# A change to a kernel

A Trainium2 kernel in raw Bass. Each change is traced through the code before it is run; then its result is given, and at the end why.

## The inputs

From the reference program:

~~~python
D_MODEL = 1024
BATCH = 1
SEQ = 1024
DEPTH = 1
DN_HEADS = 8
DN_HEAD_DIM = 64
DN_WIDTH = DN_HEADS * DN_HEAD_DIM
DN_CONV = 3
DN_CHUNK = 64
ATT_GROUPS = ((128, 1), (512, 4), (2048, 16))
N_GROUPS = 3
ATT_HEADS_PER_GROUP = 8
ATT_HEAD_DIM = 64
ATT_HEADS = N_GROUPS * ATT_HEADS_PER_GROUP
ATT_WIDTH = ATT_HEADS * ATT_HEAD_DIM
ATT_OUT_WIDTH = ATT_HEADS_PER_GROUP * ATT_HEAD_DIM
ATT_BLOCK = 64
ALIBI_MAX = 8.0
D_FF = 2816
FFN_CONV = 3
IN_PROJ_SIZES = (3 * DN_WIDTH, DN_WIDTH, 2 * DN_HEADS, 2 * DN_HEADS,
                 ATT_WIDTH, ATT_WIDTH, ATT_WIDTH, D_MODEL, D_MODEL)
D_IN_PROJ = 3 * DN_WIDTH + DN_WIDTH + 4 * DN_HEADS + 3 * ATT_WIDTH + 2 * D_MODEL
EPS = 1e-6
NEG_INF = -1e30
PLE_DIM = 256
NORM_EPS = 1e-6
S5_WIDTH = 512
S5_GROUP = 16
S5_GROUPS = S5_WIDTH // S5_GROUP
S5_STATE = 64
S5_DT_MIN = 1e-3
S5_DT_MAX = 1e-1
LRU_WIDTH = 1280
LRU_HEADS = 10
LRU_HEAD_DIM = LRU_WIDTH // LRU_HEADS
LRU_C = 8.0
CONV_WIDTH = 4
_drawn_inputs = setup_inputs
def setup_inputs(seed=0):
    out = dict(first_inputs(seed))
    for name, value in second_inputs(seed + 1).items():
        if name != "x":
            out[name + "_2"] = value
    return out
def setup_inputs(seed=0):
    import zlib
    import numpy as np
    out = dict(_drawn_inputs(seed))
    spreads = {}
    factors = {'attn_q_norm_w': 8.0,
     'attn_k_norm_w': 8.0,
     's5_a_re_2': 200.0,
     'lru_b_a_2': 50.268,
     'lru_b_x_2': 30.011,
     's5_a_im_2': 36.632,
     's5_log_dt_2': 39.192,
     's5_b_re_2': 49.44,
     's5_b_im_2': 50.256,
     's5_c_re_2': 50.496,
     's5_c_im_2': 49.784}
    for name, (base, spread) in spreads.items():
        noise = np.random.default_rng([zlib.crc32(name.encode()), seed]).standard_normal(out[name].shape)
        drawn = base * np.exp(spread * noise) if base else spread * noise
        out[name] = __import__('jax').numpy.asarray(drawn.astype(out[name].dtype))
    for name, factor in factors.items():
        out[name] = (out[name] * factor).astype(out[name].dtype)
    return out
~~~

## The kernel

This version passes the check below. Parts that the changes do not touch are left out, as marked.

~~~python
from contextlib import ExitStack
import numpy as np
import concourse.bass as bass
from concourse import mybir
F32 = mybir.dt.float32
F32R = mybir.dt.float32r
ALU = mybir.AluOpType
ACT = mybir.ActivationFunctionType
AXX = mybir.AxisListType.X
ds = bass.ds
P = 128
T = 1024
H = T // 2
# ... lines 14 to 19 left out
NT = 8
FT = 22
KB = 1024
DENSE = [
# ... lines 24 to 26 left out
    ("attnout", 4, [4, 4]),
# ... lines 28 to 47 left out
        for other, count, tiles in DENSE:
# ... lines 49 to 57 left out
        per = len([i for i in range(body) if i % 2 == self.slot])
# ... lines 59 to 63 left out
        self.row = it * body + pos
# ... lines 65 to 68 left out
def last_block(name):
    n = 0
    for other, count, tiles in DENSE:
        n += count * len(tiles)
        if other == name:
            return n
# ... lines 75 to 113 left out
    same = (i % 2) == (j % 2)
# ... lines 115 to 126 left out
def program(nc, a, out):
    with ExitStack() as ctx:
# ... lines 129 to 131 left out
        def once(name):
            first.append(nc.alloc_semaphore(name))
            return first[-1]
        slab = ctx.enter_context(nc.sbuf_tensor("slab", [P, 207 * KB // 4], F32))
        base = nc.lookup_mloc(slab).addr
        def at(name, kb, shape, dt=F32):
            assert kb * KB + int(np.prod(shape[1:])) * 4 <= 207 * KB, name
            return nc.alloc_sbuf_tensor_at(name, shape, dt, offset=base + int(kb * KB))
# ... lines 140 to 155 left out
        IDENT, ONES, BLK = con("ident"), con("ones"), con("blk")
        DP = [ctx.enter_context(nc.psum_tensor(f"DP{i}", [P, T], F32)) for i in range(2)]
        B45 = ctx.enter_context(nc.psum_tensor("B45", [P, T], F32))
        B67 = ctx.enter_context(nc.psum_tensor("B67", [P, T], F32))
# ... lines 160 to 162 left out
        mm_done = sem("mm_done")
# ... lines 164 to 171 left out
        def load(sp, b, src, row=None):
# ... lines 173 to 211 left out
        def product(pe, b, hi, lo, tiles=None, within=None):
            pe.wait_ge(w_split, b.n + 1)
            pe.wait_ge(psum_free[b.slot], b.loads - 1)
            for k in range(b.kt):
# ... lines 216 to 219 left out
                for w, x, one, end in ((WH, hi, k == 0, False), (WH, lo, False, False),
                                       (WL, hi, False, k == b.kt - 1)):
                    for half in range(2):
                        mm = pe.matmul(DP[b.slot][:, half * H:half * H + H], w[b.slot][:, k, :],
                                       x[:, k, half * H:half * H + H], start=one, stop=end)
            mm.then_inc(mm_done, 1)
        part_ready = sem("part_ready")
        part_read = sem("part_read")
        def product_into(pe, b, dst, k0, kt, hi, lo):
            for k in range(kt):
                for w, x, one, end in ((WH, hi, k == 0, False), (WH, lo, False, False),
                                       (WL, hi, False, k == kt - 1)):
                    for half in range(2):
                        mm = pe.matmul(dst[:, half * H:half * H + H], w[b.slot][:, k0 + k, :],
                                       x[:, k, half * H:half * H + H], start=one, stop=end)
            return mm
# ... lines 236 to 253 left out
        SQ = [at(f"SQ{i}", S0 + 4 * i, [P, T]) for i in range(2)]
# ... lines 255 to 273 left out
        def norm_pe(pe, c):
            for k in range(KD):
                pe.wait_ge(sq_ready, c.nt + k + 1)
                for half in range(2):
                    mm = pe.matmul(B67[:, half * H:half * H + H], ONES, SQ[k % 2][:, half * H:half * H + H],
                                   start=(k == 0), stop=(k == KD - 1))
                mm.then_inc(sq_used, 1)
# ... lines 281 to 300 left out
        VZ = at("VZ", S0 + 16, [P, 10, 2, P])
        SS = [at(f"SS{i}", S0 + 26 + 2 * i, [P, 2, 256]) for i in range(2)]
        PP = [at(f"PP{i}", S0 + 30 + 2 * i, [P, 2, 256]) for i in range(2)]
        PTS = [at(f"PTS{i}", S0 + 34 + 2 * i, [P, 4, P]) for i in range(2)]
# ... lines 305 to 310 left out
        BANK = [x[:, i * H:i * H + H] for x in (DP[0], DP[1], B45, B67) for i in range(2)]
        SPS, PTP, PVP, SUMS = BANK[4:6], BANK[6], BANK[7][:, 0:P], BANK[7][:, 256:256 + 4 * NT]
        bias_in = once("bias_in")
        rkb_ready, qa_ready, kraw_ready, vr_ready, asq_ready, sums_done, art_ready, rkt_ready, spread_ready, kz_done = (
            once(n) for n in ("rkb_ready", "qa_ready", "kraw_ready", "vr_ready", "asq_ready", "sums_done", "art_ready",
                              "rkt_ready", "spread_ready", "kz_done"))
        vt_ready, vn_ready, sb_ready = once("vt_ready"), once("vn_ready"), once("sb_ready")
        s_ready, s_read, mx_ready, nm_ready, p_ready, pt_ready, pt_evac, pv_ready, pv_evac = (once(n) for n in (
# ... lines 319 to 350 left out
        SEL = at("SEL", S0 + 44, [8, NPAIR, P])
# ... lines 352 to 354 left out
        sel_in = once("sel_in")
        st_t, st_evac, st_step, st_sub, st_exp, st_w = (once(n) for n in (
            "st_t", "st_evac", "st_step", "st_sub", "st_exp", "st_w"))
        wb_ready, wb_used, og_sum, gb_done = (once(n) for n in (
# ... lines 359 to 361 left out
        PAIRS = [B45, B67]
        def attn_pe(pe):
# ... lines 364 to 384 left out
            def values(i, t):
# ... lines 386 to 394 left out
                for h in range(2):
                    for c, (v, _) in enumerate(chunks):
                        n = h * len(chunks) + c
                        mm = pe.matmul(PVP, VZ[:, v, h, :], PTS[t % 2][:, n, :], start=(n == 0),
                                       stop=(n == 2 * len(chunks) - 1))
                mm.then_inc(pv_ready, 1)
# ... lines 401 to 405 left out
            def square_sums(i, pos):
# ... lines 407 to 410 left out
                for t in range(NT):
                    o = 16 * pos + 2 * t
                    sq = ASQ[:, P * t:P * t + P] if pos else att_tokens(i % NG, t)(ASQ[:, :])
                    mm = pe.matmul(SUMS[:, o:o + 2], sq, BLK[:, 0:P:64], start=True, stop=True)
                mm.then_inc(sums_done, 1)
# ... lines 416 to 458 left out
            def spread_w(n):
# ... lines 460 to 466 left out
                for half in range(2):
                    mm = pe.matmul(PAIRS[n % 2][:, half * H:half * H + H], SEL[:, p, :],
                                   STM[g][:, half * H:half * H + H], start=True, stop=True)
                mm.then_inc(wb_ready, 1)
# ... lines 471 to 484 left out
        def attn_act(act):
# ... lines 486 to 511 left out
            def spread_v(i):
# ... lines 513 to 516 left out
                for h in range(2):
                    o = slice(64 * h, 64 * h + 64)
# ... lines 519 to 534 left out
            def take_k(i):
# ... lines 536 to 539 left out
                for h in range(2):
                    r = slice(64 * h, 64 * h + 64)
# ... lines 542 to 611 left out
        def attn_dve(dve):
# ... lines 613 to 647 left out
            def scale_k(i):
                b = att_block(i, 1)
                dve.wait_ge(spread_ready, i + 1)
                for h in range(2):
                    r = slice(64 * h, 64 * h + 64)
# ... lines 653 to 725 left out
                pool.wait_ge(wb_used, NG * p + g + 1)
                if g == 2:
                    pool.wait_ge(og_sum, 2 * p + 1)
                pool.tensor_tensor(OG[0][:, p, :], OG[0][:, p, :], OG[g][:, p, :], ALU.add).then_inc(og_sum, 1)
        SG = [at(f"SG{i}", S0 + 4 * i, [P, T]) for i in range(2)]
        sg_ready, sg_used, mx_done = sem("sg_ready"), sem("sg_used"), sem("mx_done")
        def mix_pe(pe, name):
            with pe.Fori(0, 8) as m:
                product(pe, Block(name, m, 0), XH, XL)
                product(pe, Block(name, m, 1), YH, YL)
        def mix_act(act, name, done):
            with act.Fori(0, 8) as m:
                b = Block(name, m, 0)
                act.wait_ge(mm_done, b.n + 1)
                act.wait_ge(sg_used, m + done)
                act.activation(SG[0][:, :], DP[b.slot][:, :], ACT.Sigmoid).then_inc(sg_ready, 1)
                act.wait_ge(sg_ready, m + (done + 1))
                act.sem_inc(psum_free[b.slot], 1)
        def mix_dve(dve, name, done, add, first):
            with dve.Fori(0, 8) as m:
                b = Block(name, m, 1)
                dve.wait_ge(mm_done, b.n + 1)
                dve.wait_ge(sg_ready, m + (done + 1))
                o = MX[:, ds(m, 1), :].rearrange("p a n -> p (a n)")
                if add:
                    dve.tensor_tensor(SG[1][:, :], SG[0][:, :], DP[b.slot][:, :], ALU.mult).then_inc(sg_used, 1)
                    dve.wait_ge(sg_used, m + (done + 1))
                    dve.tensor_tensor(o, o, SG[1][:, :], ALU.add).then_inc(mx_done, 1)
                else:
                    dve.tensor_tensor(o, SG[0][:, :], DP[b.slot][:, :], ALU.mult).then_inc(sg_used, 1)
                    dve.wait_ge(sg_used, m + (done + 1))
# ... lines 757 to 763 stand in the diff
        XX = [[at(f"XX{v}{e}", 120 + 4 * v + 2 * e, [P, 2, 2, P]) for e in range(2)] for v in range(2)]
        YY = [[at(f"YY{v}{e}", S0 + 38 + 4 * v + 2 * e, [P, 2, 2, P]) for e in range(2)] for v in range(2)]
        CM, SB = at("CM", S0, [P, 6, 2, 64]), at("SB", S0 + 3, [P, 2, P])
        CUM, ABN = at("CUM", S0 + 4, [P, 5, 2, NT, 8]), at("ABN", S0 + 6.5, [P, NT, 48])
        RB = [at(f"RB{e}", S0 + 8 + 2 * e, [P, 2, 2, P]) for e in range(2)]
        PM = [at(f"PM{e}", S0 + 12 + e, [P, 2, 2, 64]) for e in range(2)]
        TMP, V1, V2, OQ = (at(n, S0 + 14 + i, [P, 2, 2, 64]) for i, n in enumerate(("TMP", "V1", "V2", "OQ")))
        KN = at("KN", S0 + 18, [P, NT, P])
        VB = at("VB", S0 + 22, [P, 2, NT, P])
        OD, OSQ = at("OD", S0 + 30, [P, NT, P]), at("OSQ", S0 + 34, [P, NT, P])
        PSC = at("PSC", S0 + 46, [P, 3, 2, NT, 2])
        RK = [at(f"RK{i}", S0 + 46.375 + 0.125 * i, [P, 2, NT, 2]) for i in range(2)]
        EGT = at("EGT", S0 + 46.625, [P, 2 * NT, NPAIR])
        SS16 = at("SS16", S0 + 46.875, [P, 2 * NT])
        VT, CVT = at("VT", 116, [P, T]), at("CVT", 124, [P, T])
        DSQ = at("DSQ", S0 + 38, [P, T])
        mx_dram = nc.dram_tensor("mx_dram", [P, KD, T], F32, kind="Internal").ap()
        AB = at("AB", 96, [48, T])
        AB1, AB2 = at("AB1", 100, [16, T]), at("AB2", 104, [16, T])
        NEA = at("NEA", 108, [16, 1])
        PT_X, PT_U, PT_E = BANK[0:2], BANK[2:4], BANK[4:6]
        PT_V, PT_S = BANK[6], BANK[7]
        cm_in, mx_out = once("cm_in"), once("mx_out")
        mx_in = [once(f"mx_in{i}") for i in range(4)]
        ab_set, ab_act, ab_dve, abt, abn_ready, cum_ps, cum_act, cum_dve = (once(n) for n in (
# ... lines 789 to 796 stand in the diff
        lp_ready, lpm_ready, lxt_ready, lx_ready, lu_ready, ly_ready = ([once(f"{n}{e}") for e in range(2)] for n in (
            "lp_ready", "lpm_ready", "lxt_ready", "lx_ready", "lu_ready", "ly_ready"))
        ks_ready, qs_ready, tmp_ready, oq_ready, v_ps, v1_ready, v2_ready, ds_ready, qkv_ready, st_ready, oqs_ready, \
            o_done = (once(n) for n in ("ks_ready", "qs_ready", "tmp_ready", "oq_ready", "v_ps", "v1_ready", "v2_ready",
                                        "ds_ready", "qkv_ready", "st_ready", "oqs_ready", "o_done"))
        o_sq, o_red, o_w, o_root, o_scale, o_norm, o_turned, oa_done = (once(n) for n in (
            "o_sq", "o_red", "o_w", "o_root", "o_scale", "o_norm", "o_turned", "oa_done"))
        NL = 6
        NGRP = NPAIR * NT
        def grp(n):
            return n // NT, n % NT, n % 2, n // 2 % 2
        def chunk(s, d):
            return 7 - s if d else s
        def toks(s, d):
            return slice(P * chunk(s, d), P * chunk(s, d) + P)
        def updates(n):
            return n // NT * 7 + n % NT
        def twice(v):
            return v.rearrange("p (a k) -> p a k", a=1).broadcast_to([P, 2, P])
        def part(x, l, t):
            return x.rearrange("p (m t b) -> p t m b", t=2, b=2 << l)[:, t]
        def halves(y, l):
            b = 2 << l
            whole = y[:, :, :, :]
            row = whole.ap[0]
            return bass.AP(whole.tensor, whole.offset + b, ap=[[row[0], row[1]], [2 * P - b, 2], [2 * b, P // b], [1, b]])
        def beta(p):
            return ABN[:, :, 32:48].rearrange("p c (d h) -> p d c h", d=2)[:, :, :, 2 * p:2 * p + 2]
        def mx_spill(sp, m):
            sp.wait_ge(gb_done, m + 1)
            sp.dma_start(mx_dram[:, m, :], GB[m][:, :]).then_inc(mx_out, 16)
        def mx_fill(sp):
            sp.wait_ge(mx_out, 128)
            sp.wait_ge(qkv_ready, NGRP - 2)
            sp.dma_start(MX[:, 0:2, :], mx_dram[:, 0:2, :]).then_inc(mx_in[0], 16)
            for e in range(2):
                sp.wait_ge(lu_ready[e], 16 * NL)
            sp.dma_start(MX[:, 4:6, :], mx_dram[:, 4:6, :]).then_inc(mx_in[2], 16)
            sp.dma_start(MX[:, 6:8, :], mx_dram[:, 6:8, :]).then_inc(mx_in[3], 16)
            sp.wait_ge(qkv_ready, NGRP)
            sp.dma_start(MX[:, 2:4, :], mx_dram[:, 2:4, :]).then_inc(mx_in[1], 16)
        def out_block(m):
            return Block("attnout", m // 2, m % 2)
        def attnout_pe(pe):
            def ab_turn(k):
                if k == 2:
                    pe.wait_ge(ab_act, 5)
                    pe.wait_ge(ab_dve, 2)
                    for c in range(NT):
                        tr = pe.transpose(B45[:, 48 * c:48 * c + 48], AB[:, P * c:P * c + P], IDENT[0:48, 0:48])
                    tr.then_inc(abt, 1)
            def cum_sums(k):
                if k == 2:
                    pe.wait_ge(abn_ready, 1)
                    for kind in range(2):
                        for d in range(2):
                            o = H + (2 * kind + d) * 64
                            mm = pe.matmul(B45[:, o:o + 64].rearrange("p (c h) -> p c h", h=8),
                                           con("ones") if kind else con("tri", d, P), ABN[:, :, 8 * d:8 * d + 8],
                                           start=True, stop=True)
                    mm.then_inc(cum_ps, 1)
# ... lines 858 to 871 left out
        def attnout_dve(dve):
            dve.wait_ge(og_sum, 2 * NPAIR)
            dve.memset(AB[:, :], 0.0).then_inc(ab_set, 1)
            for m in range(8):
# ... lines 876 to 886 left out
                if m == 5:
# ... lines 888 to 894 left out
                    for h in range(2):
                        r = slice(64 * h, 64 * h + 64)
                        dve.tensor_copy(EGT[r, :, :], CUM[r, 3].rearrange("p d c (q h) -> p h (d c) q", h=2)[:, h]
                                        ).then_inc(cum_dve, 1)
        def delta_pe(pe):
            def scan1(n):
# ... lines 901 to 903 left out
                else:
                    pe.wait_ge(st_zero, p + 1)
                    pe.wait_ge(vb_ready, p + 1)
                for d in range(2):
                    mm = pe.matmul(PT_S[:, P * d:P * d + P], KQ[:, 0, toks(s, d)], SB[:, d, :], start=True, stop=True)
                mm.then_inc(ks_ready, 1)
                if n:
                    pe.wait_ge(o_done, n)
                for d in range(2):
                    mm = pe.matmul(PT_V[:, P * d:P * d + P], KQ[:, 1, toks(s, d)], SB[:, d, :], start=True, stop=True)
                mm.then_inc(qs_ready, 1)
            def scan2(n):
# ... lines 916 to 918 left out
                pe.wait_ge(oq_ready, n + 1)
                for d in range(2):
                    for h in range(2):
                        o = 256 + P * d + 64 * h
                        mm = pe.matmul(PT_V[:, o:o + 64], YY[v][e][:, d, h, :], TMP[:, d, h, :], start=True, stop=True)
                mm.then_inc(v_ps, 1)
            def scan3(n):
                p, s, e, v = grp(n)
                if s < 7:
                    pe.wait_ge(v2_ready, updates(n) + 1)
                    for d in range(2):
                        mm = pe.matmul(PT_S[:, 256 + P * d:256 + P * d + P], KN[:, chunk(s, d), :],
                                       V2[:, d].rearrange("p h n -> p (h n)"), start=True, stop=True)
                    mm.then_inc(ds_ready, 1)
                pe.wait_ge(v1_ready, n + 1)
                for d in range(2):
                    for h in range(2):
                        o = P * d + 64 * h
                        mm = pe.matmul(PT_V[:, o:o + 64], DQ[v][e][:, d, h, 1, :], V1[:, d, h, :], start=True, stop=True)
                mm.then_inc(qkv_ready, 1)
            def spread_g(n):
                p, s, e, v = grp(n)
                pe.wait_ge(rb_ready, n + 1)
                if n >= 2:
                    pe.wait_ge(y0_ready, n - 1)
                else:
                    pe.wait_ge(cum_dve, 4)
                for d in range(2):
                    mm = pe.matmul(PT_E[e][:, 256 * d:256 * d + 256], ONES, RB[e][:, d].rearrange("p h n -> p (h n)"),
                                   start=True, stop=True)
                mm.then_inc(r_ready, 1)
            def gram(n, d):
                p, s, e, v = grp(n)
# ... lines 952 to 964 stand in the diff
                pe.wait_ge(dec_ready, 2 * n + 2)
                for d in range(2):
                    for h in range(2):
                        o = P * (2 * d + h)
                        tr = pe.transpose(PT_E[e][:, o:o + P], DQ[v][e][:, d, h, 0, :], IDENT)
                tr.then_inc(a_turned, 1)
            def turn_x0(n):
                p, s, e, v = grp(n)
                pe.wait_ge(x0_ready, n + 1)
                for d in range(2):
                    for h in range(2):
                        o = P * (2 * d + h)
                        tr = pe.transpose(PT_E[e][:, o:o + P], XX[v][e][:, d, h, :], IDENT)
                tr.then_inc(x_turned, 1)
            def times_a(n, l):
                p, s, e, v = grp(n)
                if l == 0:
                    pe.wait_ge(y0_ready, n + 1)
                if n // 2 * NL + l:
                    pe.wait_ge(ly_ready[e], n // 2 * NL + l)
                for d in range(2):
                    for h in range(2):
                        o = 64 * (2 * d + h)
                        mm = pe.matmul(PT_U[e][:, o:o + 64].rearrange("p (m b) -> p m b", b=2 << l),
                                       AA[v][e][:, d, h, :], part(YY[v][e][:, d, h, :], l, 1 - d), start=True, stop=True)
                mm.then_inc(lp_ready[e], 1)
            def turn_y(n, l):
                p, s, e, v = grp(n)
                if n // 2 * 5 + l > 1:
                    pe.wait_ge(lx_ready[e], n // 2 * 5 + l - 1)
                for d in range(2):
                    for h in range(2):
                        o = P * (2 * d + h)
                        tr = pe.transpose(PT_X[e][:, o:o + P], YY[v][e][:, d, h, :], IDENT)
                tr.then_inc(lxt_ready[e], 1)
            def times_x(n, l):
# ... lines 1001 to 1004 left out
                for d in range(2):
                    for h in range(2):
                        o = 256 + 64 * (2 * d + h)
                        mm = pe.matmul(PT_U[e][:, o:o + 64], XX[v][e][:, d, h, :], PM[e][:, d, h, :],
                                       start=True, stop=True)
                mm.then_inc(lu_ready[e], 1)
# ... lines 1011 to 1017 left out
            def square_sums(p, i):
                pe.wait_ge(dsq_ready, 2 * p + i + 1)
                pe.wait_ge(kn_ready, p + 1)
                if i:
                    pe.wait_ge(rt_ready, 2 * p + 1)
                for c in range(NT):
                    o = 16 * i + 2 * c
                    mm = pe.matmul(PT_S[:, o:o + 2], DSQ[:, P * c:P * c + P], BLK[:, 0:P:64], start=True, stop=True)
                mm.then_inc(ss_ready, 1)
# ... lines 1027 to 1029 left out
                    if p and k == 1:
                        scan1(a)
                    if p < NPAIR and k == 2:
                        spread_g(NT * p)
                    if p and k == 3:
                        scan2(a)
                    if p < NPAIR and k == 4:
                        spread_g(NT * p + 1)
                    if p and k == 5:
                        scan3(a)
                    if p and k == 7:
                        scan1(b)
                return hook
            def scans_last(p):
                b = NT * p - 1
                def hook(k):
                    if p and k == 1:
                        scan2(b)
                    if p and k == 3:
                        scan3(b)
                    if k == 6:
                        pe.wait_ge(cv_silu, 3 * p + 1)
                        if p:
                            pe.wait_ge(o_done, NT * p)
                        for c in range(NT):
                            tr = pe.transpose(B67[:, P * c:P * c + P], KQ[:, 0, P * c:P * c + P], IDENT)
                        tr.then_inc(k_turned, 1)
                return hook
            def during_v(p):
                def hook(k):
                    if k == 1:
                        square_sums(p, 0)
                    if k == 5:
                        gram(NT * p, 0)
                        gram(NT * p + 1, 0)
                    if k == 7:
                        square_sums(p, 1)
                return hook
            def during_z(p):
                def hook(k):
                    if p and k == 0:
                        turn_o(p - 1)
                    if k == 2:
                        gram(NT * p, 1)
                        gram(NT * p + 1, 1)
                    if k == 4:
                        turn_a(NT * p)
                    if k == 5:
                        turn_a(NT * p + 1)
                    if k == 7:
                        pe.wait_ge(cv_silu, 3 * p + 3)
                        if p:
                            pe.wait_ge(oa_done, p)
                        else:
                            pe.wait_ge(rt_ready, 2)
                        for c in range(NT):
                            tr = pe.transpose(B67[:, P * c:P * c + P], VT[:, P * c:P * c + P], IDENT)
                        tr.then_inc(v_turned, 1)
                return hook
            def between(p, m, q):
                if m:
                    a = NT * p + 2 * m - 2
                    if q == 0:
                        scan1(a)
                    if q == 1:
                        scan2(a)
                    if q == 2:
                        scan3(a)
                    if q == 3:
                        scan1(a + 1)
                    if q == 4:
                        scan2(a + 1)
                    if q == 5:
                        scan3(a + 1)
                if m < 3:
                    n = NT * p + 2 * m + 2
                    if q == 0:
                        spread_g(n)
                    if q == 1:
                        spread_g(n + 1)
                    if q == 3:
                        gram(n, 0)
                    if q == 4:
                        gram(n + 1, 0)
                    if q == 5:
                        gram(n, 1)
                    if q == 6:
                        gram(n + 1, 1)
                    if q == 7:
                        turn_a(n)
                    if q == 8:
                        turn_a(n + 1)
                    if q == 10:
                        turn_x0(n)
                    if q == 11:
                        turn_x0(n + 1)
            for p in range(NPAIR):
                if p:
                    for e in range(2):
                        pe.wait_ge(lx_ready[e], 5 * 4 * p)
                product(pe, Block("dn", p, 0), XH, XL, within=scans_first(p))
                if p:
                    for e in range(2):
                        pe.wait_ge(ly_ready[e], NL * 4 * p)
                product(pe, Block("dn", p, 1), XH, XL, within=scans_last(p))
                product(pe, Block("dn", p, 2), XH, XL, within=during_v(p))
                product(pe, Block("dn", p, 3), XH, XL, within=during_z(p))
                turn_x0(NT * p)
                turn_x0(NT * p + 1)
                freed(pe, Block("dn", p, 2))
                freed(pe, Block("dn", p, 3))
                pe.wait_ge(cm_in, 16)
                for m in range(4):
                    a = NT * p + 2 * m
                    for l in range(NL):
                        times_a(a, l)
                        times_a(a + 1, l)
                        if l:
                            turn_y(a, l)
                            turn_y(a + 1, l)
                        between(p, m, 2 * l)
                        times_x(a, l)
                        times_x(a + 1, l)
                        between(p, m, 2 * l + 1)
            for e in range(2):
# ... lines 1155 to 1178 left out
        def delta_act(act):
# ... lines 1180 to 1200 left out
            def exponential(n):
                e = n % 2
                act.wait_ge(ex_ready, n + 1)
                act.activation(RB[e][:, :, :, :], RB[e][:, :, :, :], ACT.Exp).then_inc(e_ready, 1)
            def take_a(n):
                p, s, e, v = grp(n)
                act.wait_ge(a_turned, n + 1)
                for d in range(2):
                    for h in range(2):
                        o = P * (2 * d + h)
                        cp = act.activation(AA[v][e][:, d, h, :], PT_E[e][:, o:o + P], ACT.Copy,
                                            scale=PSC[:, 0, d, chunk(s, d), h:h + 1])
                cp.then_inc(aa_ready, 1)
            def take_y0(n):
                p, s, e, v = grp(n)
                act.wait_ge(x_turned, n + 1)
                act.activation(YY[v][e][:, :, :, :].rearrange("p d h n -> p (d h n)"), PT_E[e], ACT.Copy).then_inc(
# ... lines 1218 to 1223 left out
            def conv_mid(p, pos):
                b, i = Block("dn", p, pos), (1, 0, 2)[pos]
                act.wait_ge(mm_done, b.n + 1)
                if 3 * p + pos:
                    act.wait_ge(cv_silu, 3 * p + pos)
# ... lines 1229 to 1232 left out
            def conv_silu(p, pos):
                act.wait_ge(cv_dve, 6 * p + 2 * pos + 2)
                dst = (KQ[:, 0, :], KQ[:, 1, :], VT[:, :])[pos]
                act.activation(dst, CVT[:, :], ACT.Silu).then_inc(cv_silu, 1)
                if pos < 2:
                    act.wait_ge(cv_silu, 3 * p + pos + 1)
                    if 2 * p + pos:
                        act.wait_ge(ss_ready, 2 * p + pos)
                    act.activation(DSQ[:, :], dst, ACT.Square).then_inc(dsq_ready, 1)
            def root(p, i):
                act.wait_ge(ss_ready, 2 * p + i + 1)
                act.activation(RK[p % 2][:, i].rearrange("p c h -> p (c h)"), PT_S[:, 16 * i:16 * i + 16], ACT.Sqrt,
                               bias=EPS).then_inc(rt_ready, 1)
            def o_square(p):
                act.wait_ge(o_done, NT * p + NT)
                act.activation(OSQ[:, :, :], OD[:, :, :], ACT.Square).then_inc(o_sq, 1)
            def o_roots(p):
                act.wait_ge(o_w, 2 * p + 2)
                act.activation(SS16[:, :], SS16[:, :], ACT.Sqrt, bias=EPS).then_inc(o_root, 1)
            def between(p, m, q):
                if m:
                    a = NT * p + 2 * m - 2
                    if q == 0:
                        scale_qs(a)
                    if q == 1:
                        values(a)
                    if q == 3:
                        scale_qs(a + 1)
                    if q == 4:
                        values(a + 1)
                if m < 3:
                    n = NT * p + 2 * m + 2
                    if q == 2:
                        exponential(n)
                    if q == 4:
                        exponential(n + 1)
                    if q == 7:
                        take_a(n)
                    if q == 8:
                        take_a(n + 1)
                    if q == 10:
                        take_y0(n)
                    if q == 11:
                        take_y0(n + 1)
            for p in range(NPAIR):
                a, b = NT * p - 2, NT * p - 1
                if p:
                    scale_qs(a)
                exponential(NT * p)
                if p:
                    values(a)
                exponential(NT * p + 1)
                if p:
                    scale_qs(b)
                conv_mid(p, 0)
                if p:
                    values(b)
                conv_silu(p, 0)
                if p:
                    o_square(p - 1)
                act.wait_ge(k_turned, p + 1)
                act.activation(KN[:, :, :].rearrange("p c n -> p (c n)"), B67[:, :], ACT.Copy).then_inc(kn_ready, 1)
                conv_mid(p, 1)
                root(p, 0)
                if p:
                    o_roots(p - 1)
                conv_silu(p, 1)
                conv_mid(p, 2)
                root(p, 1)
                conv_silu(p, 2)
                take_a(NT * p)
                take_a(NT * p + 1)
                z = Block("dn", p, 3)
                act.wait_ge(mm_done, z.n + 1)
                act.activation(OA[:, p, :], DP[z.slot][:, :], ACT.Silu).then_inc(z_ready, 1)
                act.wait_ge(z_ready, p + 1)
                act.sem_inc(psum_free[z.slot], 1)
                take_y0(NT * p)
                take_y0(NT * p + 1)
                for m in range(4):
                    a = NT * p + 2 * m
                    for l in range(NL):
                        if l:
                            take_x(a, l)
                            take_x(a + 1, l)
                        between(p, m, 2 * l)
                        between(p, m, 2 * l + 1)
            for n in (NGRP - 2, NGRP - 1):
                scale_qs(n)
                values(n)
            o_square(NPAIR - 1)
            o_roots(NPAIR - 1)
        def delta_dve(dve):
            def exponents(n):
                p, s, e, v = grp(n)
                dve.wait_ge(r_ready, n + 1)
                for d in range(2):
                    for h in range(2):
                        o, i = 256 * d + P * h, 2 * p + h
                        x = dve.scalar_tensor_tensor(out=RB[e][:, d, h, :], in0=PT_E[e][:, o:o + P],
                                                     scalar=CUM[:, 0, d, chunk(s, d), i:i + 1], in1=con("mneg", d, P),
                                                     op0=ALU.subtract, op1=ALU.add)
                x.then_inc(ex_ready, 1)
            def decayed(n, d):
                p, s, e, v = grp(n)
                dve.wait_ge(g_ready, 2 * n + d + 1)
                dve.wait_ge(e_ready, n + 1)
                for h in range(2):
                    x = dve.scalar_tensor_tensor(out=DQ[v][e][:, d, h], in0=PT_E[e][:, 256 * h:256 * h + 256].rearrange(
                                                     "p (a n) -> p a n", a=2),
                                                 scalar=RK[p % 2][:, 0, chunk(s, d), h:h + 1],
                                                 in1=twice(RB[e][:, d, h, :]), op0=ALU.mult, op1=ALU.mult)
                x.then_inc(dec_ready, 1)
            def residual(n):
                p, s, e, v = grp(n)
                dve.wait_ge(ks_ready, n + 1)
                for d in range(2):
                    for h in range(2):
                        o, c = P * d + 64 * h, chunk(s, d)
                        x = dve.scalar_tensor_tensor(out=TMP[:, d, h, :], in0=PT_S[:, o:o + 64],
                                                     scalar=PSC[:, 1, d, c, h:h + 1],
                                                     in1=VB[:, d, c, 64 * h:64 * h + 64], op0=ALU.mult, op1=ALU.add)
                x.then_inc(tmp_ready, 1)
            def update(n):
                p, s, e, v = grp(n)
                dve.wait_ge(ds_ready, updates(n) + 1)
                for d in range(2):
                    for h in range(2):
                        r, o = slice(64 * h, 64 * h + 64), 256 + P * d + 64 * h
                        x = SB[r, d, 64 * h:64 * h + 64]
                        c = NT * d + chunk(s, d)
                        x = dve.scalar_tensor_tensor(out=x, in0=x, scalar=EGT[r, c, p:p + 1], in1=PT_S[r, o:o + 64],
                                                     op0=ALU.mult, op1=ALU.add)
                x.then_inc(st_ready, 1)
            def outputs(n):
                p, s, e, v = grp(n)
                dve.wait_ge(qkv_ready, n + 1)
                if s < 4:
                    dve.wait_ge(oq_ready, n + 1)
                else:
                    dve.wait_ge(oqs_ready, 4 * p + s - 3)
                for d in range(2):
                    x = dve.tensor_tensor(OD[:, chunk(s, d), :], PT_V[:, P * d:P * d + P],
# ... lines 1376 to 1424 left out
                dve.scalar_tensor_tensor(out=OA[:, p, :], in0=B67[:, :], scalar=col("dnw"), in1=OA[:, p, :],
                                         op0=ALU.mult, op1=ALU.mult).then_inc(oa_done, 1)
            def inverse_root(p, i):
                dve.wait_ge(rt_ready, 2 * p + i + 1)
                r = RK[p % 2][:, i].rearrange("p c h -> p (c h)")
                dve.reciprocal(r, r).then_inc(rk_ready, 1)
                dve.wait_ge(rk_ready, 2 * p + i + 1)
            def between(p, m, q):
                if m:
                    a = NT * p + 2 * m - 2
                    if q == 0:
                        residual(a)
                    if q == 2:
                        update(a)
                        outputs(a)
                    if q == 3:
                        residual(a + 1)
                    if q == 5:
                        update(a + 1)
                        outputs(a + 1)
                if m < 3:
                    n = NT * p + 2 * m + 2
                    if q == 1:
                        exponents(n)
                    if q == 3:
                        exponents(n + 1)
                    if q == 4:
                        decayed(n, 0)
                    if q == 5:
                        decayed(n + 1, 0)
                    if q == 6:
# ... lines 1456 to 1464 stand in the diff
                    residual(a)
                exponents(NT * p)
                if p:
                    update(a)
                    outputs(a)
                exponents(NT * p + 1)
                if p:
                    residual(b)
                taps(p, 0)
                if p:
# ... lines 1475 to 1485 stand in the diff
                inverse_root(p, 0)
                rk = RK[p % 2][:, 0].rearrange("p (d c) h -> p d c h", d=1).broadcast_to([P, 2, NT, 2])
                dve.tensor_tensor(PSC[:, 0], beta(p), rk, ALU.mult)
                for i in (1, 2):
                    dve.tensor_tensor(PSC[:, i], CUM[:, i, :, :, 2 * p:2 * p + 2], rk, ALU.mult)
                if p:
                    o_scaled(p - 1)
                decayed(NT * p, 0)
                decayed(NT * p + 1, 0)
                if p:
                    o_out(p - 1)
                taps(p, 2)
                inverse_root(p, 1)
                decayed(NT * p, 1)
                decayed(NT * p + 1, 1)
                dve.wait_ge(v_turned, p + 1)
                for d in range(2):
                    x = dve.tensor_tensor(VB[:, d].rearrange("p c (h n) -> p c h n", h=2),
                                          B67[:, :].rearrange("p (c h n) -> p c h n", c=NT, h=2),
                                          beta(p)[:, d].rearrange("p c (h k) -> p c h k", k=1).broadcast_to(
                                              [P, NT, 2, 64]), ALU.mult)
                x.then_inc(vb_ready, 1)
                dve.wait_ge(vb_ready, p + 1)
                dve.wait_ge(st_zero, p + 1)
                for m in range(4):
                    a = NT * p + 2 * m
                    for l in range(NL):
                        masked(a, l)
                        masked(a + 1, l)
                        between(p, m, 2 * l)
                        corrected(a, l)
# ... lines 1517 to 1527 left out
        def delta_pool(pool):
            def spread(n):
                p, s, e, v = grp(n)
                if n >= 2:
                    pool.wait_ge(dec_ready, 2 * n - 2)
# ... lines 1533 to 1560 left out
            pool.wait_ge(mm_done, last_block("attnout"))
# ... lines 1562 to 1606 left out
        def plain_pe(pe, name, hi, lo, tiles=None):
# ... lines 1608 to 1713 left out
        BZ = at("BZ", 8, [P, 2, NP5, 16])
# ... lines 1715 to 1730 left out
        s5p_in, pr_chain, pr_dt, pr_angle, pr_act, pr_xb, pr_ca, pr_kl, pr_ep = (once(n) for n in (
            "s5p_in", "pr_chain", "pr_dt", "pr_angle", "pr_act", "pr_xb", "pr_ca", "pr_kl", "pr_ep"))
        pr_w1t, pr_w1, pr_kps, pr_ks, pr_zero, pr_out = (once(n) for n in (
            "pr_w1t", "pr_w1", "pr_kps", "pr_ks", "pr_zero", "pr_out"))
        HALF = [x[:, i * H:i * H + H] for x in BANKS for i in range(2)]
# ... lines 1736 to 1771 left out
        def prep_pe(pe):
# ... lines 1773 to 1782 left out
            for n in range(8):
                g = n % 2
                r = slice(64 * g, 64 * g + 64)
                for i in range(4):
                    t = 4 * (n // 2) + i
                    for ri in range(2):
                        mm = pe.matmul(HALF[n][0:16, P * i:P * i + P], BZ[r, ri, t, :],
                                       KL[r, ri, t].rearrange("p j c -> p (j c)"), start=(ri == 0), stop=(ri == 1))
                mm.then_inc(pr_kps, 1)
# ... lines 1792 to 1896 left out
        with nc.Block() as block:
            @block.sync
            def _(sp):
# ... lines 1900 to 1934 left out
                sp.wait_ge(mm_done, last_block("mixa"))
# ... lines 1936 to 1970 left out
            def _(act):
# ... lines 1972 to 1981 left out
                mx_split(act, None, 0, MX, last_block("mixa"))
# ... lines 1983 to 2030 left out
        SV = [at(f"SV{i}", S0 + 32.5 + 4 * i, [P, 2, 4, P]) for i in range(2)]
# ... lines 2032 to 2035 left out
        WS = [at(f"WS{i}", 70 + 4 * i, [P, 2, 4, P]) for i in range(2)]
# ... lines 2037 to 2077 left out
        def s5_pe(pe):
# ... lines 2079 to 2098 left out
            for b in range(4):
                pe.wait_ge(ws_in[b % 2], 16 * (b // 2 + 1))
                for ri in range(2):
                    for i in range(4):
                        for g in range(2):
                            mm = pe.matmul(HALF[2 * b + ri][64 * g:64 * g + 64, P * i:P * i + P],
                                           WS[b % 2][:, ri, i, 64 * g:64 * g + 64], U5[:, 2 * (4 * b + i) + g, :],
                                           start=True, stop=True)
                mm.then_inc(p_ps, 1)
# ... lines 2108 to 2113 left out
            for b in range(4):
# ... lines 2115 to 2117 left out
                for g in range(2):
                    r = slice(64 * g, 64 * g + 64)
                    for i in range(4):
# ... lines 2121 to 2123 left out
                        mm = pe.matmul(o, SV[b % 2][r, 1, i, :], WS[b % 2][r, 1, i, :], start=False, stop=True)
                mm.then_inc(y_ps, 1)
# ... lines 2126 to 2135 left out
        def s5_act(act):
# ... lines 2137 to 2182 left out
            act.wait_ge(mm_done, last_block("glu"))
# ... lines 2184 to 2258 left out
        def s5_pool(pool):
# ... lines 2260 to 2272 left out
            for p in range(NPAIR):
                pool.wait_ge(yh_ready, 8 + p + 1)
                pool.wait_ge(mm_done, last_block("glu"))
# ... lines 2276 to 2348 left out
        def lru_act(act):
# ... lines 2350 to 2358 left out
            act.wait_ge(mm_done, last_block("mixs"))
# ... lines 2360 to 2480 left out
        def lru_pool(pool):
            pool.wait_ge(mm_done, last_block("mixs"))
# ... lines 2483 to 2532 left out
        def end_act(act):
            act.wait_ge(mm_done, last_block("lru"))
# ... lines 2535 to 2544 left out
            mx_split(act, None, KD, MX, last_block("gatel"))
# ... lines 2546 to 2698 left out
    arrays.update(cst=cst, bias=bias, levels=levels, sel=sel)
# ... lines 2700 to 2771 left out
~~~

## The check

Each version is built for the chip and then run in the instruction-level simulator with its race detector on. The run must end, and the outputs must be finite and agree with the reference within bounds. A version can fail by a data race, a semaphore race, a deadlock, NaN or inf, wrong values, a read of memory that it has not written, or a refusal by the build. The simulator fills memory that was never written with NaN and refuses most reads of bytes that still belong to an earlier tile.

## Change 1, to the kernel above

~~~diff
--- before.py
+++ after.py
@@ -757,7 +757,7 @@
                     dve.sem_inc(mx_done, 1)
                 dve.wait_ge(mx_done, m + (done + 1))
                 dve.sem_inc(psum_free[b.slot], 1)
-        KQ, KZ = at("KQ", 64, [P, 2, T]), at("KZ", 72, [P, 2, T])
+        KQ = at("KQ", 64, [P, 2, T])
         OA = at("OA", 80, [P, NPAIR, T])
         DQ = [[at(f"DQ{v}{e}", 96 + 8 * v + 4 * e, [P, 2, 2, 2, P]) for e in range(2)] for v in range(2)]
         AA = [[at(f"AA{v}{e}", 112 + 4 * v + 2 * e, [P, 2, 2, P]) for e in range(2)] for v in range(2)]
@@ -789,8 +789,8 @@
             "ab_set", "ab_act", "ab_dve", "abt", "abn_ready", "cum_ps", "cum_act", "cum_dve"))
         cv_mid, cv_dve, cv_silu, dsq_ready, ss_ready, rt_ready, rk_ready, z_ready = (once(n) for n in (
             "cv_mid", "cv_dve", "cv_silu", "dsq_ready", "ss_ready", "rt_ready", "rk_ready", "z_ready"))
-        kz_ready, k_turned, kn_ready, v_turned, vb_ready, st_zero = (once(n) for n in (
-            "kz_ready", "k_turned", "kn_ready", "v_turned", "vb_ready", "st_zero"))
+        k_turned, kn_ready, v_turned, vb_ready, st_zero = (once(n) for n in (
+            "k_turned", "kn_ready", "v_turned", "vb_ready", "st_zero"))
         rb_ready, r_ready, ex_ready, e_ready, g_ready, dec_ready, a_turned, aa_ready, x0_part, x0_ready, x_turned, \
             y0_ready = (once(n) for n in ("rb_ready", "r_ready", "ex_ready", "e_ready", "g_ready", "dec_ready",
                                           "a_turned", "aa_ready", "x0_part", "x0_ready", "x_turned", "y0_ready"))
@@ -952,13 +952,13 @@
                 if d == 0:
                     pe.wait_ge(ex_ready, n + 1)
                     if s < 2:
-                        pe.wait_ge(kz_ready, p + 1)
                         pe.wait_ge(cv_silu, 3 * p + 2)
                 else:
                     pe.wait_ge(dec_ready, 2 * n + 1)
                 for h in range(2):
                     mm = pe.matmul(PT_E[e][:, 256 * h:256 * h + 256].rearrange("p (a n) -> p a n", a=2),
-                                   KZ[:, h, toks(s, d)], KQ[:, :, toks(s, d)], start=True, stop=True)
+                                   KQ[64 * h:64 * h + 64, 0, toks(s, d)], KQ[64 * h:64 * h + 64, :, toks(s, d)],
+                                   start=True, stop=True)
                 mm.then_inc(g_ready, 1)
             def turn_a(n):
                 p, s, e, v = grp(n)
@@ -1456,9 +1456,6 @@
                         decayed(n, 1)
                     if q == 7:
                         decayed(n + 1, 1)
-            dve.wait_ge(mm_done, last_block("attnout"))
-            for h in range(2):
-                dve.memset(KZ[64 - 64 * h:128 - 64 * h, h, :], 0.0)
             for p in range(NPAIR):
                 a, b = NT * p - 2, NT * p - 1
                 if p:
@@ -1475,11 +1472,6 @@
                     outputs(b)
                     dve.wait_ge(qs_ready, NT * p)
                 dve.memset(SB[:, :, :], 0.0).then_inc(st_zero, 1)
-                dve.wait_ge(cv_silu, 3 * p + 1)
-                for h in range(2):
-                    r = slice(64 * h, 64 * h + 64)
-                    x = dve.tensor_copy(KZ[r, h, :], KQ[r, 0, :])
-                x.then_inc(kz_ready, 1)
                 if p:
                     o_sums(p - 1)
                 taps(p, 1)
~~~

### Trace

1. The diff, in order.
   - Hunk 1 removes `KZ` at 72 KiB, [P, 2, T]. `KQ` stays at 64 KiB.
   - Hunk 2 removes the semaphore `kz_ready`.
   - Hunk 3, in `gram`, removes the wait on `kz_ready`. The stationary operand becomes `KQ[64h:64h+64, 0, toks]` and the moving operand `KQ[64h:64h+64, :, toks]`. The output is still `PT_E[e]`.
   - Hunk 4 removes the wait on `last_block("attnout")` and the two zero memsets from `delta_dve`.
   - Hunk 5 removes the wait `cv_silu >= 3p+1`, the two copies into `KZ` and their increment.

2. Space and names. Nothing grows. `KQ` is [P, 2, 1024] fp32, 8 KiB, so it covers 64 to 72 KiB. No printed line outside the diff names `KZ` or `kz_ready`. This closes as far as the printed lines show.

3. Does the product keep its value? The old `KZ[:, h]` held K on rows 64h..64h+63 and zeros on the other 64. The contraction over 128 rows gave the sum over head h. The new one contracts those 64 rows only, with slot 0 of `KQ` (K) stationary, and K and Q moving. For p=0, n=0, d=0, `toks` is 0:128. The stationary is [64, 128], the moving [64, 2, 128] and the output [128, 2, 128]. For n=7, d=0 it is 896:1024, and for d=1 it is 0:128. The numbers are the same.

4. Are the operands legal? Both start at partition 0 for h=0 and 64 for h=1, so the row positions agree, and both are allowed starts. The output has 256 columns per matmul, half a bank. `prep_pe` already issues fp32 matmuls with operands on `r = slice(64 * g, 64 * g + 64)`. Legal.

5. Who writes `KQ` before the first read? `conv_silu(p, 0)` writes `KQ[:, 0, :]` and `conv_silu(p, 1)` writes `KQ[:, 1, :]`, with `cv_silu` reaching 3p+1 and 3p+2. `gram` keeps `pe.wait_ge(cv_silu, 3 * p + 2)` for s < 2. That is 2 for p=0 and 11 for p=3, which covers both halves. Later grams of the pair follow on the same queue. The next write of K is `conv_silu(p+1, 0)`, after `conv_mid(p+1, 0)` has waited on `mm_done` of block ("dn", p+1, 0). The Trainium skill states that matmuls complete in program order, so every gram of pair p is past. Closed.

6. Did the removed `cv_silu` wait protect `CVT`? The DVE goes on to `taps(p, 1)`, while `conv_silu(p, 0)` reads `CVT`. The body of `taps` is left out. On ACT, `conv_mid(p, 1)` comes after `act.wait_ge(cv_silu, 3 * p + 1)`, and `taps(p, 2)` shows no outer `cv_silu` wait either, before or after the change. `conv_mid` hands over through `cv_mid`, whose wait lies in the omitted lines. No printed line shows `taps(p, 1)` relying on the removed wait, and no failure can be drawn from it.

7. Did the removed `mm_done` wait protect other DVE writes? For p=0 the DVE first runs `exponents(0)`, which waits `r_ready >= 1`. That increment comes from `spread_g(0)` at k=2 inside the product of ("dn", 0, 0). `spread_g` stands on PE behind all attnout matmuls and also waits `rb_ready`, from a pool program that itself waits `last_block("attnout")`. In-order PE completion gives the same ordering before RB or `SB` is written. The dropped wait is covered.

8. Can a cycle or a missed count arise? `kz_ready` had one increment per pair and one kind of waiter, and both sides are gone. `st_zero` is still incremented once per pair. No deadlock is found.

9. Which banks does `gram` write? `BANK[4:6]` are the two halves of `B45`, each 512 fp32 = 2 KiB, one bank. For e=0, h=0 writes columns 0..255 and h=1 writes columns 256..511 of that same bank, all 128 output partitions each, so all four quadrants. Before the change both matmuls used all 128 rows of the array. Now h=0 uses rows 0..63 and h=1 rows 64..127, two different row tiles.

10. Does anything keep those two matmuls apart? They are adjacent in the `for h in range(2)` loop. Only the second carries `then_inc(g_ready, 1)`, and there is no wait between them. The Trainium skill's PSUM page says different row tiles may not access one bank at the same time and software must synchronise them. It reports two such writes into one bank × quadrant raising PSUM_COLLISION, from 4 fp32 columns up. Each write here has 256 columns. The tensor engine page puts the starts of matmuls on distinct row groups about 4 ns apart, so the 256-column streams overlap. In-order completion does not separate them, and disjoint columns do not help because the conflict is by bank and quadrant.

11. Do other places share the pattern? `prep_pe` uses row halves g = n % 2 but sends each n to `HALF[n]`, so neighbours on different row tiles go to different banks. The matmuls of `s5_pe` with output `HALF[2 * b + ri][64 * g:...]` are column tiles with all rows as input, which may share a bank. The one with `SV[b % 2][r, ...]` has its output in omitted lines. `gram(n, 0)` followed by `gram(n+1, 0)` changes to the other bank, and a gram that returns to a bank first waits on `dec_ready` or `ex_ready`, which orders it behind the earlier gram there, so only the pair inside one gram collides. It recurs for both d and for all 32 n.

12. Weighing. Values, operand legality and data readiness hold, and the removed waits are replaced or shown unneeded by the printed lines. What remains is the unordered pair of row-tile writes into one bank of `PT_E[e]`, first met at `gram(0, 0)` while the V product of pair 0 runs. It stands on every schedule. The only doubt is whether the race detector follows row tiles of one engine. The forecast is a PSUM bank conflict reported as a data race.

Verdict before the run: it fails with a data race (chance of passing: 30 in 100).

### Result

The version failed with a data race.

~~~text
PsumBankConflict: PSUM bank conflict (core 0): PE WRITE(B45) and the earlier PE WRITE(B45) both use PSUM bank 4, partitions 0-31, and nothing orders them: the earlier instruction is PE instruction #3815 and engine PE is only synchronized with PE instructions through #3790. PSUM collision: two Tensor Engine matmuls from different row tiles (stationary operands at SBUF partitions 0 and 64, tiling mode 64x128) write the same PSUM bank quadrant (partitions 0-127 and 0-127) without ordering. The PE array runs different row tiles of one tiling mode concurrently; on trn2 this is NRT error 1004 (PSUM_COLLISION) at 4 or more fp32 columns per matmul and silently wrong sums at 1-2 columns.
Prior Instruction I-12238 :  PE Matmult wait:S[cv_silu]>=2 out=[dt.float32@B45_set:[[1024, 128], [1, 256]]] in=[dt.float32@KQ_114_set:[[2048, 64], [1024, 2], [1, 128]], dt.float32@KQ_114_set:[[2048, 64], [1, 128]]] start_tensor_calc=True stop_tensor_calc=True tile_size=(64, 128) tile_position=(0, 0) 
Current Instruction I-12239 :  PE Matmult out=[dt.float32@B45_set+256:[[1024, 128], [1, 256]]] in=[dt.float32@KQ_114_set+131072:[[2048, 64], [1024, 2], [1, 128]], dt.float32@KQ_114_set+131072:[[2048, 64], [1, 128]]] start_tensor_calc=True stop_tensor_calc=True tile_size=(64, 128) tile_position=(64, 0)  update:S[g_ready]++1
~~~

## Trying a fix

Steps 9 and 10 found this fault. I-12238 and I-12239 are the h=0 and h=1 matmuls of `gram(0, 0)`, row tiles 0 and 64, both in bank 4 with no wait between. A repair must make h=1 wait for h=0's completion; a `g_half` count in PE issue order supplies that without restoring `KZ`.

~~~diff
--- before.py
+++ after.py
@@ -790,6 +790,6 @@
         cv_mid, cv_dve, cv_silu, dsq_ready, ss_ready, rt_ready, rk_ready, z_ready = (once(n) for n in (
             "cv_mid", "cv_dve", "cv_silu", "dsq_ready", "ss_ready", "rt_ready", "rk_ready", "z_ready"))
-        k_turned, kn_ready, v_turned, vb_ready, st_zero = (once(n) for n in (
-            "k_turned", "kn_ready", "v_turned", "vb_ready", "st_zero"))
+        g_half, k_turned, kn_ready, v_turned, vb_ready, st_zero = (once(n) for n in (
+            "g_half", "k_turned", "kn_ready", "v_turned", "vb_ready", "st_zero"))
         rb_ready, r_ready, ex_ready, e_ready, g_ready, dec_ready, a_turned, aa_ready, x0_part, x0_ready, x_turned, \
             y0_ready = (once(n) for n in ("rb_ready", "r_ready", "ex_ready", "e_ready", "g_ready", "dec_ready",
@@ -957,7 +957,11 @@
                     pe.wait_ge(dec_ready, 2 * n + 1)
                 for h in range(2):
+                    if h:
+                        pe.wait_ge(g_half, 2 * n - e + 2 * d + 1)
                     mm = pe.matmul(PT_E[e][:, 256 * h:256 * h + 256].rearrange("p (a n) -> p a n", a=2),
                                    KQ[64 * h:64 * h + 64, 0, toks(s, d)], KQ[64 * h:64 * h + 64, :, toks(s, d)],
                                    start=True, stop=True)
+                    if h == 0:
+                        mm.then_inc(g_half, 1)
                 mm.then_inc(g_ready, 1)
             def turn_a(n):
~~~

Each h=1 write now follows its h=0 write. PE issues grams as (0,0), (1,0), (0,1), (1,1), so the counts are 1, 2, 3, 4, and the next two n start at 5; `2n - e + 2d + 1` matches. Between grams in one bank, `dec_ready` and `ex_ready` already order. `g_half` takes the place of `kz_ready`. The remaining risk is a fault in `taps`, whose lines are left out, uncovered by the dropped `cv_silu` wait. Chance of passing: 87 in 100.

The patched version passed the check.

The run confirms that `g_half` orders the two writes in each `gram` and that its counts complete; the patched version was not run on a chip. The patch cures the fault and keeps `KZ`, its copies and `kz_ready` out. The wait is one repair and not the only one, as the word "must" above suggests: outputs of the two row tiles in different banks would not need it. It gives up the overlap of the two row tiles: PE waits for h=0 to complete before it issues h=1 or anything behind it. No printed line shows another place to mend.

## Why change 1 failed

The deciding rule stands in the message and on the Trainium skill's PSUM page: different row tiles of one tiling mode may not write one bank × quadrant without ordering. Before the change both matmuls contracted all 128 rows of the zero-padded `KZ`, so there was one row tile and PE queue order sufficed. A chip would be harmed: the page measured error 1004 from 4 fp32 columns up, and each matmul here has 256. No run here was on a chip.

The trace in hindsight. The forecast was right. Steps 9 and 10 decided it, and they hold. The message settles the one doubt of step 12: the detector does follow row tiles of one engine. Step 6 rested on the left-out body of `taps`, and step 11 left the output `o` of the `SV` matmul open. The patched version also runs without the `KZ` copies and the waits that went with them, and that simulator pass supports steps 6 to 8 without settling the chip. No second fault showed.

To carry over. When a zero-padded full-height stationary operand is replaced by partition slices at 0 and 64, check that matmuls from different row tiles of one tiling mode with no ordering between them never write the same PSUM bank × quadrant; disjoint columns there do not separate them.
